# A change to a kernel

A Trainium2 kernel in raw Bass. Each change is traced through the code before it is run; then its result is given, and at the end why.

## The inputs

From the reference program:

~~~python
D_MODEL = 1024
BATCH = 1
SEQ = 1024
DEPTH = 1
D_MIX = D_MODEL
C_CONV = D_MIX // 2
V_HEAD = 64
N_HEADS = (D_MIX - C_CONV) // V_HEAD
QK_NOPE = 64
QK_ROPE = 32
QK_HEAD = QK_NOPE + QK_ROPE
Q_LORA = D_MODEL // 4
KV_LORA = D_MODEL // 8
CONV_K = 31
CONV_PAD = CONV_K // 2
D_FF = 256 * ((8 * D_MODEL // 3 + 255) // 256)
N_MOD = 9
W_IN_COLS = 2 * C_CONV + Q_LORA + KV_LORA + QK_ROPE
ROPE_THETA = 10000.0
Q_BLOCK = 128
EPS = 1e-6
kernel_name = "hybrid_conv_mla_macaron_adaln_encoder"
_drawn_inputs = setup_inputs
def setup_inputs(seed: int = 0) -> dict:
    key = jax.random.key(seed)
    ks = jax.random.split(key, 24)
    def w(k, shape, fan_in):
        return jax.random.normal(k, shape, jnp.float32) * (fan_in ** -0.5)
    def gain(k, shape):
        return 1.0 + 0.01 * jax.random.normal(k, shape, jnp.float32)
    def bias(k, shape):
        return 0.01 * jax.random.normal(k, shape, jnp.float32)
    L = DEPTH
    return {
        "x": jax.random.normal(ks[0], (BATCH, SEQ, D_MODEL), jnp.float32),
        "c": jax.random.normal(ks[1], (BATCH, D_MODEL), jnp.float32),
        "positions": jnp.broadcast_to(jnp.arange(SEQ, dtype=jnp.int32), (BATCH, SEQ)),
        "w_ada": w(ks[2], (L, D_MODEL, N_MOD * D_MODEL), D_MODEL),
        "b_ada": bias(ks[3], (L, N_MOD * D_MODEL)),
        "ffn1_wg": w(ks[4], (L, D_MODEL, D_FF), D_MODEL),
        "ffn1_wu": w(ks[5], (L, D_MODEL, D_FF), D_MODEL),
        "ffn1_wd": w(ks[6], (L, D_FF, D_MODEL), D_FF),
        "w_in": w(ks[7], (L, D_MODEL, W_IN_COLS), D_MODEL),
        "g_q_lat": gain(ks[8], (L, Q_LORA)),
        "g_kv_lat": gain(ks[9], (L, KV_LORA)),
        "w_q_up": w(ks[10], (L, Q_LORA, N_HEADS * QK_HEAD), Q_LORA),
        "w_kv_up": w(ks[11], (L, KV_LORA, N_HEADS * (QK_NOPE + V_HEAD)), KV_LORA),
        "g_q_head": gain(ks[12], (L, QK_HEAD)),
        "g_k_head": gain(ks[13], (L, QK_HEAD)),
        "conv_w": w(ks[14], (L, CONV_K, 1, C_CONV), CONV_K),
        "conv_b": bias(ks[15], (L, C_CONV)),
        "g_conv_ln": gain(ks[16], (L, C_CONV)),
        "b_conv_ln": bias(ks[17], (L, C_CONV)),
        "w_out": w(ks[18], (L, D_MIX, D_MODEL), D_MIX),
        "ffn2_wg": w(ks[19], (L, D_MODEL, D_FF), D_MODEL),
        "ffn2_wu": w(ks[20], (L, D_MODEL, D_FF), D_MODEL),
        "ffn2_wd": w(ks[21], (L, D_FF, D_MODEL), D_FF),
        "g_final": gain(ks[22], (L, D_MODEL)),
    }
def setup_inputs(seed=0):
    import zlib
    import numpy as np
    out = dict(_drawn_inputs(seed))
    spreads = {}
    factors = {'b_ada': 4.855,
     'g_q_lat': 8.0,
     'g_kv_lat': 8.0,
     'g_q_head': 8.0,
     'g_k_head': 8.0,
     'conv_b': 8.0,
     'g_conv_ln': 8.0,
     'b_conv_ln': 8.0,
     'g_final': 5.628}
    for name, (base, spread) in spreads.items():
        noise = np.random.default_rng([zlib.crc32(name.encode()), seed]).standard_normal(out[name].shape)
        drawn = base * np.exp(spread * noise) if base else spread * noise
        out[name] = __import__('jax').numpy.asarray(drawn.astype(out[name].dtype))
    for name, factor in factors.items():
        out[name] = (out[name] * factor).astype(out[name].dtype)
    return out
~~~

## The kernel

This version passes the check below. Parts that the changes do not touch are left out, as marked.

~~~python
from contextlib import ExitStack
import numpy as np
import concourse.bass as bass
from concourse import mybir
from concourse.alu_op_type import AluOpType as ALU
ACT = mybir.ActivationFunctionType
AX_X = mybir.AxisListType.X
F32 = mybir.dt.float32
F32R = mybir.dt.float32r
I32 = mybir.dt.int32
P = 128
HALF = 512
# ... lines 13 to 15 left out
def build(nc, A, out):
    D = A["x"].shape[2]
    S = A["x"].shape[1]
    FF = A["ffn1_wg"].shape[2]
    KC = D // P
# ... lines 21 to 35 left out
    N_MOD = A["w_ada"].shape[2] // D
    SH1, S1, G1, SHM, SMX, GM, SH2, S2, G2 = range(N_MOD)
# ... lines 38 to 50 left out
    with ExitStack() as ctx:
        def sem(name):
            return ctx.enter_context(nc.semaphore(name))
        def region(size, *variants):
            made = []
            for v in variants:
                with ExitStack() as inner:
                    used = 0
                    for name, shape, dt in v:
                        used += int(np.prod(shape[1:])) * 4
                        made.append(inner.enter_context(nc.sbuf_tensor(name, shape, dt)))
                    assert used <= size, (v, used, size)
            ctx.enter_context(nc.sbuf_tensor(f"region_{made[0].name}", [P, size // 4], F32))
            return made
        def sb(name, shape, dt=F32):
            return ctx.enter_context(nc.sbuf_tensor(name, shape, dt))
        KB = 1024
        ident = sb("ident", [P, P])
        ones = sb("ones", [P, P])
        CC = CH // P
        V_BADA, V_C = 0, N_MOD * KC
# ... lines 72 to 74 left out
        NV = V_GKV + KVL // P
        vect = sb("vect", [P, NV])
        silu_c = sb("silu_c", [P, KC])
        modc = sb("modc", [P, N_MOD * KC])
# ... lines 79 to 85 left out
        HC = KC // 2
        FORM = [P, 2, HC, HALF]
# ... lines 88 to 105 left out
        W1, ring, PX, PW, E0, E1, sq, rt = region(
            32 * KB, [("W1", [P, CPG, 2, 2, KC, P], F32R)],
            [("ring", [P, 8, 2, HC, P], F32R)],
# ... lines 109 to 113 left out
        PT, R3m, XS, _xs4, ada_first, _xs5, third_c, T2, T3, wl, czh, czl, qkT, _x4, mixT = region(
            32 * KB, [("PT", [P, 2, 2, 2, HALF], F32R), ("R3m", [P, NT, HALF], F32)], [("XS", [P, NT, D], F32)],
            [("_xs4", [P, THALF, D], F32), ("ada_first", [P, KC, 2, 2 * P], F32)],
            [("_xs5", [P, THALF, D], F32), ("third_c", [P, HC, 2, 3 * P], F32)],
# ... lines 118 to 123 left out
        def block_rows(st, c):
            if st < 2:
                return (ada_first, ada_wide)[st][:, c]
            of, first = (third_a, 0) if c < 2 else (third_b, 2) if c < HC else (third_c, HC)
            return of[:, c - first]
        BLOCK_KC = ((0, 1), (2, 3, 4), (5, 6, 7))
# ... lines 130 to 141 left out
        ada_raw, ada_acc, grow, _r8, third_b, B12, adat, lata, cwr, posr, posf, posc, zz, pp, gm_row = region(
            16 * KB, [("ada_raw", [P, 2, D], F32), ("ada_acc", [P, D], F32), ("grow", [P, D], F32)],
# ... lines 144 to 149 left out
            [("pp", [P, 2, S], F32), ("gm_row", [P, D], F32)])
        tmp = sb("tmp", [P, 2, HALF])
        ps = ctx.enter_context(nc.psum_tensor("ps", [P, 8, HALF], F32))
        MISC = 7
# ... lines 154 to 156 left out
        consts = sem("consts")
        vec_tr = sem("vec_tr")
        vec_ok = sem("vec_ok")
        silu_ok = sem("silu_ok")
        ada01_in = [[sem(f"ada_block{st}_in{half}") for half in range(2)] for st in range(3)]
        first_step, first_sum, first_col = sem("first_step"), sem("first_sum"), sem("first_col")
        acc_used = sem("acc_used")
# ... lines 164 to 170 stand in the diff
        h_dram = nc.dram_tensor("h_saved_rows", (P, NT, D), F32).ap()
        class Sems:
            pass
        sumsq, mean_sq, rms_inv, scaled = sem("sumsq"), sem("mean_sq"), sem("rms_inv"), sem("scaled")
        turned, modulated, x_hi, x_lo = sem("turned"), sem("modulated"), sem("x_hi"), sem("x_lo")
        class Norm:
            def __init__(self, before, banks, forms):
# ... lines 178 to 180 left out
                self.t_forms = before // 2 * 4 * HC
# ... lines 182 to 185 left out
            def place(self, u):
                h, i = divmod(u, KC)
                return h, i, i // 2 + HC * (i % 2) if self.forms and h == 1 else i
            def cut(self, h, kc):
                i = kc if h == 0 or not self.forms else 2 * (kc % HC) + kc // HC
# ... lines 191 to 235 left out
        ns[2].aside = grow[:]
# ... lines 237 to 276 left out
        def act_hi_gu(e, f, g, c, gate_free, ms=(0, 1)):
            for m in ms:
                raw = (rawg, rawu)[m]
                e.wait_ge(*(f.g_in, f.u_in)[m](g * 16 + 16))
                if m == 0 and gate_free is not None:
                    e.wait_ge(*f.gu_mm(gate_free))
                e.activation(W1[:, c, m, HI], raw[:, :, c * P:(c + 1) * P], ACT.Copy).then_inc(f.gu_hi.sem, 1)
# ... lines 284 to 293 left out
        def x_form(h, kc, xx):
            return ((B11, B21), (B12, B22))[h][kc // HC][:, xx, kc % HC]
        def pe_gateup(e, f, n, g, first=False, after={}, ahead=KC, x_at=x_old, bank_free=None):
            for s, (c, h) in enumerate(FIRST_STEPS if first else STEPS):
                if not (first and s < 2):
                    e.wait_ge(*f.mul(g * 4 + s - 1))
                for m in range(2):
                    e.wait_ge(*f.gu_lo(g * (2 * CPG) + (2 * c + m + 1)))
                    bank = 2 * (s % 2) + m
                    if bank_free is not None and s < 2:
# ... lines 304 to 347 left out
        def quadrant(M, c, j):
            return (rawg, rawu)[M % 2][:, j * HC:(j + 1) * HC, c * P:(c + 1) * P]
        def summed(n):
            return sums[:, n].rearrange("p (k j) -> p k j", j=P)
        def left_source(M, k):
            return {K_P1: (quadrant(M, 0, 0), 0), K_P2: (quadrant(M, 0, 1), 0), K_P3: (summed(2), 3), K_P6: (summed(1), 2),
                    K_P7: (summed(3), 4), K_P5: (summed(0), 1), K_P4: (quadrant(M, 1, 1), 0)}[k]
        def wait_raw(e, f, M):
            e.wait_ge(*(f.g_in, f.u_in)[M % 2](16 * (M // 2 + 1)))
        def dve_first_sum(e, f, n, s):
            a11, a12, a21, a22 = (quadrant(FIRST_M, c, j) for c in range(2) for j in range(2))
            a, b, op, need = ((a21, a22, ALU.add, 0), (summed(0), a11, ALU.subtract, 1), (a12, summed(1), ALU.subtract, 2),
                              (a11, a21, ALU.subtract, 0))[s]
            if s == 0:
                wait_raw(e, f, FIRST_M)
                e.wait_ge(t_lo, n.t_forms + 2 * HC)
            if need:
                e.wait_ge(*f.w_sum(need))
            e.tensor_tensor(summed(s), a, b, op).then_inc(f.w_sum.sem, 1)
        def pool_sums(e, f, n, M):
            a11, a12, a21, a22 = (quadrant(M, c, j) for c in range(2) for j in range(2))
            wait_raw(e, f, M)
            e.wait_ge(t_lo, n.t_forms + 2 * HC)
            done = (M - FIRST_M) * 4
            for s, (a, b, op, need, freed) in enumerate(((a21, a22, ALU.add, 0, K_P5), (summed(0), a11, ALU.subtract, 1, K_P6),
                                                         (a12, summed(1), ALU.subtract, 2, K_P3),
# ... lines 374 to 378 left out
                e.tensor_tensor(summed(s), a, b, op).then_inc(f.w_sum.sem, 1)
        def act_left_hi(e, f, M, k):
# ... lines 381 to 389 left out
            e.activation(ring[:, n % RING, HI], src, ACT.Copy).then_inc(f.w_hi.sem, 1)
# ... lines 391 to 398 left out
        def pe_product(e, f, n, M, k):
            place = product(M, k) - 1
            e.wait_ge(*f.w_lo(place + 1))
            if M == FIRST_M:
# ... lines 403 to 406 left out
                elif k >= K_P6:
                    e.wait_ge(t_lo, n.t_forms + (2 * HC + 2 * (k - K_P6 + 1) if f is fs[0] else 4 * HC))
# ... lines 409 to 417 left out
        def act_first(e, f, M):
# ... lines 419 to 423 left out
            e.activation(tmp[:, M % 2], ps[:, product_bank(M, K_P1)], ACT.Copy).then_inc(f.w_first.sem, 1)
# ... lines 425 to 430 left out
        def dve_out(e, f, M, what):
# ... lines 432 to 436 left out
            def slot(what):
# ... lines 438 to 442 left out
                elif f is fs[0]:
                    e.wait_ge(t_lo, 4 * HC)
# ... lines 445 to 471 left out
        def pool_hidden_sums(e, f, n, g, parts):
            if g == 0:
# ... lines 474 to 476 left out
                e.wait_ge(t_lo, n.t_forms + 4 * HC)
# ... lines 478 to 567 left out
        def act_cut(e, f, n):
# ... lines 569 to 574 left out
            e.activation(pair(f, n)[:, 0, HI], left_raw(n), ACT.Copy).then_inc(f.cut_hi.sem, 1)
            wait_right(e, f, n)
            e.activation(pair(f, n)[:, 1, HI], right_raw(n), ACT.Copy).then_inc(f.cut_hi.sem, 1)
# ... lines 578 to 598 left out
        def act_p1(e, f, t):
            e.wait_ge(*f.step_mm(GROUPS))
            e.activation(ub(t), bank_of(J_P1, t), ACT.Copy).then_inc(f.p_first.sem, 1)
# ... lines 602 to 606 left out
        def dve_result(e, f, what, t):
# ... lines 608 to 634 left out
            else:
                place = {"C11": ob, "C12": ob, "C22": wb, "C21": ub}[what[:3]](t)
                h = int(what[2]) - 1
                cols = slice(h * HALF, (h + 1) * HALF)
                if what[3] == "*":
                    e.wait_ge(*f.p_out(p_made(what[:3], t)))
                    ins = e.tensor_tensor(place, place, grow[:, cols], ALU.mult)
                else:
# ... lines 643 to 646 left out
                    ins = e.tensor_tensor(H[:, tile, cols], H[:, tile, cols], place, ALU.add)
                    if what in ("C12+", "C21+"):
                        ins.then_inc(f.added.sem, 1)
                    elif f is fs[1] and what == "C22+" and tile == LAST_TILE:
# ... lines 651 to 694 left out
        def down_bank_free(e, f, j, t):
# ... lines 696 to 698 left out
            elif j == J_P2:
                if t == 0:
                    e.wait_ge(*f.w_out(out_made(LAST_M, "C21")))
                if t == 3:
                    e.wait_ge(mod_ok, N_MOD - 1)
# ... lines 704 to 729 left out
        def act_square(e, n, t):
# ... lines 731 to 733 left out
            e.activation(n.aside if aside else n.rows(t), H[:, t], ACT.Square, accum_out=stat[:, t:t + 1])\
                .then_inc(sumsq, 1)
        def act_scale_row(e, n, t):
            e.wait_ge(rms_inv, n.tiles + t + 1)
            e.activation(n.rows(t), H[:, t], ACT.Copy, scale=stat[:, 2 * NT + t:2 * NT + t + 1]).then_inc(scaled, 1)
        def act_norm(e, n, shift, scale, ready, before_unit, before_rows, before_second=None):
# ... lines 740 to 754 left out
            if before_second is not None:
# ... lines 756 to 759 left out
        def t_source(n, p):
            x = (sums, SG if n.tiles == 0 else late)[p // 2]
            return base[:, p], x[:, 2 * (p % 2)], x[:, 2 * (p % 2) + 1], base[:, HC + p]
# ... lines 763 to 772 left out
        def act_hi_t(e, n, p):
            for i, (to, src) in enumerate(zip(T_ORDER, t_source(n, p))):
                e.wait_ge(t_add, n.t_forms + 4 * p + i + 1)
                e.activation(to[:, HI, p], src, ACT.Copy).then_inc(t_hi, 1)
# ... lines 777 to 781 left out
        def act_hi_late(e, n, i):
            for p in (2, 3):
                e.wait_ge(t_add, n.t_forms + 4 * p + i + 1)
                e.activation(T_ORDER[i][:, HI, p], t_source(n, p)[i], ACT.Copy).then_inc(t_hi, 1)
        def dve_lo_late(e, n, place):
            i = BY_FORM[place]
            for a, p in enumerate((2, 3)):
                e.wait_ge(t_hi, n.t_forms + 2 * HC + 2 * place + a + 1)
# ... lines 790 to 799 left out
        def pe_turn_unit(e, n, u):
# ... lines 801 to 806 left out
            for j in range(THALF):
                mm = e.transpose(ps[:, banks[i % len(banks)], j * P:(j + 1) * P],
                                 n.rows(h * THALF + j)[:, kc * P:(kc + 1) * P], ident[:])
            mm.then_inc(turned, 1)
# ... lines 811 to 815 left out
        def act_modulate(e, n, shift, scale, u):
            h, i, kc = n.place(u)
            e.wait_ge(turned, n.units + u + 1)
            if not n.forms and u >= 2:
                e.wait_ge(x_lo, n.units + u - 1)
            e.activation(modulated_at(n, u), ps[:, n.banks[h][i % len(n.banks[h])]], ACT.Identity,
                         bias=modc[:, shift * KC + kc:shift * KC + kc + 1],
                         scale=modc[:, scale * KC + kc:scale * KC + kc + 1]).then_inc(modulated, 1)
# ... lines 824 to 832 left out
        def sp_ada_piece(e, v, kc):
            if v == G1 and kc < 2:
                e.wait_ge(*fs[0].gu_mm(4))
            else:
                e.wait_ge(ada_step, v * KC + kc - 1)
            e.dma_start(ada_raw[:, kc % 2], ada_d[:, kc, v * D:(v + 1) * D]).then_inc(ada_in[kc % 2], 16)
        def dve_ada_piece(e, v, kc, src=None):
            if src is None:
                src = ada_raw[:, kc % 2]
# ... lines 842 to 848 stand in the diff
                    e.wait_ge(acc_used, v)
                e.tensor_scalar(ada_acc[:], src, silu_c[:, kc:kc + 1], None, ALU.mult).then_inc(ada_step, 1)
            else:
                e.wait_ge(ada_step, v * KC + kc)
                e.scalar_tensor_tensor(out=ada_acc[:], in0=src, scalar=silu_c[:, kc:kc + 1], in1=ada_acc[:],
                                       op0=ALU.mult, op1=ALU.add).then_inc(ada_step, 1)
        BLOCKS = len(BLOCK_KC)
# ... lines 856 to 859 left out
        def dve_block_step(e, st, c):
            n = st * KC + c
            if c % HC == 0:
                e.wait_ge(ada01_in[st][c // HC], 64 if (st, c) == (2, 0) else 32)
# ... lines 864 to 872 left out
            if n == BLOCKS * KC - 1:
                ins.then_inc(ada_step, 2 * KC)
            else:
                ins.then_inc(first_step, 1)
        def pe_block_sum(e, st):
            if st < BLOCKS - 1:
                e.wait_ge(first_step, (st + 1) * KC)
            else:
                e.wait_ge(ada_step, 2 * KC)
            for v in range(2):
                for j, kc in enumerate(BLOCK_KC[st]):
                    at = (v * len(BLOCK_KC[st]) + j) * P
                    col = v * KC + kc
                    mm = e.matmul(ps[:, MISC, col:col + 1], acc_of(st)[:, at:at + P], ones[:, 0:1], start=True, stop=True)
            if st < BLOCKS - 1:
                mm.then_inc(first_sum, 1)
            else:
                mm.then_inc(acc_used, 2)
        def dve_block_column(e, st):
            if st < BLOCKS - 1:
                e.wait_ge(first_sum, st + 1)
            else:
                e.wait_ge(acc_used, 2)
            kcs = slice(BLOCK_KC[st][0], BLOCK_KC[st][-1] + 1)
            of_block = [x[:, 0:2 * KC].rearrange("p (v k) -> p v k", k=KC)[:, :, kcs] for x in (modc, ps[:, MISC], vect)]
            ins = e.tensor_tensor(*of_block, ALU.add)
            if st < BLOCKS - 1:
                ins.then_inc(first_col, 1)
            else:
                ins.then_inc(mod_ok, 2)
        def pe_gate1_half(e, h):
            if h == 0:
                e.wait_ge(ada_step, G1 * KC + KC)
                e.wait_ge(mod_ok, 2)
# ... lines 907 to 937 stand in the diff
            for h in range(2):
                e.tensor_copy(row[:, h * HALF:(h + 1) * HALF], ps[:, ROW_BANKS[h]]).then_inc(row_ok, 1)
        def dve_half_row(e, f):
            e.tensor_scalar(grow[:], grow[:], 0.5, None, ALU.mult).then_inc(f.row_half.sem, 1)
        def ada_of(f, g):
            v = G1 + g - 2
            return v if f is fs[0] and 2 <= g and v < N_MOD else None
        def made_in(f, g):
            return ada_of(f, g - 1)
# ... lines 947 to 949 left out
        def sp_ffn(e, f, w, rows):
            e.wait_ge(*f.gu_lo(2 * CPG))
            e.dma_start(rawg[:], w[0][:, :, GW:2 * GW]).then_inc(f.g_in.sem, 16)
            if f is fs[0]:
# ... lines 954 to 962 left out
            if f is fs[0]:
                e.wait_ge(*f.gu_mm(4))
                e.dma_start(grow[:], A["b_ada"][:, G1 * D:(G1 + 1) * D].broadcast_to([P, D])).then_inc(g1_in, 16)
            else:
                e.wait_ge(t_lo, 8 * HC)
                e.dma_start(rawu[:], w[1][:, :, GW:2 * GW]).then_inc(f.u_in.sem, 16)
            for g in range(1, GROUPS):
                v = ada_of(f, g)
                for m in range(2):
# ... lines 972 to 984 left out
                    pieces = ((0, 1, 2, 3, 4, 5), (6, 7))[m] if v is not None else ()
# ... lines 986 to 995 left out
                for kc in range(2) if ada_of(f, g + 1) is not None else ():
# ... lines 997 to 1042 left out
        def act_hi_x(e, n, u):
            h, i, kc = n.place(u)
            e.wait_ge(modulated, n.units + u + 1)
            e.activation(x_form(h, kc, HI), modulated_at(n, u), ACT.Copy).then_inc(x_hi, 1)
# ... lines 1047 to 1050 left out
        def act_start(e, f, n):
# ... lines 1052 to 1054 left out
            def weights(c, m):
                e.wait_ge(*(f.g_in, f.u_in)[m](16))
                e.activation(W1[:, c, m, HI], (rawg, rawu)[m][:, :, c * P:(c + 1) * P], ACT.Copy).then_inc(f.gu_hi.sem, 1)
            def units(several):
                for u, after in zip(several, several[1:] + (None,)):
                    if u == several[0]:
                        act_modulate(e, n, SH1, S1, u)
                    if after is not None:
                        act_modulate(e, n, SH1, S1, after)
                    act_hi_x(e, n, u)
            def block(st):
                if st < BLOCKS - 1:
                    e.wait_ge(first_col, st + 1)
                else:
                    e.wait_ge(mod_ok, 2)
# ... lines 1070 to 1103 left out
        def dve_start(e, f, n):
# ... lines 1105 to 1116 left out
            steps(0, 0, HC)
            e.wait_ge(vec_tr, 2)
            e.tensor_copy(vect[:, V_CB:NV], ps[:, REST_BANK, V_CB:NV]).then_inc(vec_ok, 1)
            e.wait_ge(small_in, FIRST_SMALL)
            e.tensor_scalar(gains[0:QK, 0:1], gains[0:QK, 0:1], float(QK) ** -0.5, None, ALU.mult).then_inc(vec_ok, 1)
            steps(0, HC, KC)
# ... lines 1123 to 1125 left out
            steps(1, 0, HC)
# ... lines 1127 to 1130 left out
            steps(1, HC, KC)
# ... lines 1132 to 1169 left out
        def pe_start(e, f, n):
# ... lines 1171 to 1189 left out
            def turn_second(i):
                if i == HC - 1:
                    e.wait_ge(mod_ok, 2)
                elif i < HC:
                    e.wait_ge(modulated, n.units + KC - 2 + i)
                pe_turn_unit(e, n, KC + i)
            for kc in range(2, KC):
                if kc == KC - 1:
                    for i in range(HC):
# ... lines 1199 to 1209 left out
            for c in range(CPG):
                for i in range(KC):
                    kc = n.place(KC + i)[2]
                    if c == 0:
                        if i + HC < KC:
                            turn_second(i + HC)
# ... lines 1216 to 1221 left out
        def act_ffn(e, f, n):
            if f is fs[1]:
                act_first_group(e, f, n)
            for M in range(FIRST_M, LAST_M + 1):
                gate = M % 2 == 0
                for k in range(PRODUCTS_OF):
                    if k == 0 and not gate:
# ... lines 1229 to 1234 stand in the diff
                        act_gate(e, f, M, "C22")
                        act_gate(e, f, M, "C12")
                    if M < LAST_M:
                        act_left_hi(e, f, M + 1, k)
                    elif k == PRODUCTS_OF - 1:
                        for n in range(4):
                            act_cut(e, f, n)
# ... lines 1242 to 1257 left out
                dve_lo_t(e, n, p)
            for k in range(K_P6, PRODUCTS_OF):
                dve_left_lo(e, f, FIRST_M, k)
        def dve_ffn(e, f, n):
            (dve_start_group if f is fs[0] else dve_first_group)(e, f, n)
            for M in range(FIRST_M, LAST_M + 1):
                g, m = divmod(M, 2)
# ... lines 1265 to 1284 stand in the diff
                    if k == 0 and M > FIRST_M:
                        dve_out(e, f, M - 1, "C21")
                    for what in ((), (), ("C11",), (), ("U2",), ("V",), ("C22", "W", "C12"))[k]:
                        dve_out(e, f, M, what)
                    if M < LAST_M:
# ... lines 1290 to 1295 stand in the diff
            e.wait_ge(*f.row_half(1))
        def pool_ffn(e, f, n):
            if f is fs[1]:
                pool_sums(e, f, n, FIRST_M)
            for M in range(FIRST_M, LAST_M + 1):
                if M < LAST_M:
                    pool_sums(e, f, n, M + 1)
                if M == FIRST_M:
# ... lines 1304 to 1314 left out
        def pe_ffn(e, f, n):
            for M in range(FIRST_M, LAST_M + 1):
                g, m = divmod(M, 2)
                made = made_in(f, g)
                for k in range(PRODUCTS_OF):
                    if f is fs[1] and M == ROW_M and product_bank(M, k) == ROW_BANKS[1]:
                        e.wait_ge(row_ok, 4)
# ... lines 1322 to 1332 stand in the diff
        def at(i, m):
            return (i + m // NU, m % NU)
        def pe_max(e, i, m, p, start=False):
            i, m = at(i, m)
            hp, h = divmod(m, NH)
            t = h * THALF + p
            if start:
# ... lines 1340 to 1351 left out
        def dve_max(e, i, m, p, start=False):
            i, m = at(i, m)
# ... lines 1354 to 1357 left out
        def pe_max_row(e, i, m, first=False):
            i, m = at(i, m)
# ... lines 1360 to 1366 left out
            for p in range(THALF):
                mm = e.transpose(ps[:, MISC, p * P:(p + 1) * P], negmax[:, m % 2, p:p + 1].broadcast_to([P, P]), ident[:])
            mm.then_inc(m_row, 1)
        def act_max(e, i, m):
            i, m = at(i, m)
            hp, h = divmod(m, NH)
            e.wait_ge(m_row, i * 4 + (m + 1))
            e.activation(qkT[QK:AUG, hp, 0, HI, h * HALF:(h + 1) * HALF], ps[0:1, MISC], ACT.Copy).then_inc(m_ok, 1)
# ... lines 1375 to 1404 left out
        def act_pv_copy(e, i, m):
# ... lines 1406 to 1408 left out
            e.activation(grow[:, 0:HALF], ps[:, 6], ACT.Copy).then_inc(pv_copied, 1)
        def dve_pv_recip(e, i, m, third):
# ... lines 1411 to 1413 left out
            e.reciprocal(grow[0:VH, HALF + a:HALF + b], grow[VH:2 * VH, a:b]).then_inc(pv_rec, 1)
        def dve_pv_scale(e, i, m):
# ... lines 1416 to 1419 left out
            e.tensor_tensor(dst, grow[0:VH, 0:HALF], grow[0:VH, HALF:D], ALU.mult).then_inc(pv_out, 1)
        def act_v(e, i, hp, first=False):
# ... lines 1422 to 1424 left out
            e.activation(vs[:, hp, :, 0:VH], vn[:, :, bass.ds(hd, 1), :].rearrange("p t a d -> p t (a d)"), ACT.Copy)\
                .then_inc(v_ok, 1)
        FIRST_HEAD = (0, 2, 1, 3)
        FIRST_BANKS = (3, 2, MISC, 6)
        def head_unit(n, first):
            return (FIRST_HEAD[n], FIRST_BANKS[n]) if first else (n, MISC)
        def pe_turn_head(e, i, hp, n, first=False):
# ... lines 1432 to 1439 left out
            for k in range(THALF):
                mm = e.transpose(ps[0:QK, bank, k * P:(k + 1) * P], slot[:, 1 - u // 2, (u % 2) * THALF + k], ident[:])
# ... lines 1442 to 1444 left out
        def act_head_unit(e, i, hp, n, first=False):
# ... lines 1446 to 1448 left out
            e.activation(qkT[0:QK, hp_, m, HI, tok], ps[0:QK, bank], ACT.Copy, scale=gains[0:QK, m:m + 1])\
# ... lines 1450 to 1460 left out
        def pool_inv_rms(e, t, heads=(0, NHD)):
# ... lines 1462 to 1464 left out
            r, ms, power = (of_heads(x, slice(t, t + 1), *heads)
                            for x in (rqk, qs, mhalf[:].unsqueeze(1).broadcast_to([P, NT, 2 * NHD])))
            e.tensor_tensor(r, ms, power, ALU.pow).then_inc(qk_rstd, 1)
        def pool_late_inv_rms(e, a, b, done):
            for t in range(LATE, NT):
                r, ms, power = (of_heads(x, slice(t, t + 1), a, b)
                                for x in (rqk, qs, mhalf[:].unsqueeze(1).broadcast_to([P, NT, 2 * NHD])))
# ... lines 1472 to 1475 left out
        def pool_slot_k(e, hd, tiles, r):
            n = tiles.stop - tiles.start
            e.tensor_tensor(slot[:, 1, tiles, 0:NOPE], kn[:, tiles, bass.ds(hd, 1), :].rearrange("p t a d -> p t (a d)"),
                            r.broadcast_to([P, n, NOPE]), ALU.mult)
            return e.tensor_tensor(slot[:, 1, tiles, NOPE:QK], kr[:, tiles], r.broadcast_to([P, n, ROPE]), ALU.mult)
        def pool_slot_q(e, hd, tiles, r):
            n = tiles.stop - tiles.start
            return e.tensor_tensor(slot[:, 0, tiles], qn[:, tiles, bass.ds(hd, 1), :].rearrange("p t a d -> p t (a d)"),
                                   r.broadcast_to([P, n, QK]), ALU.mult)
# ... lines 1485 to 1508 left out
        def act_prod(e, i, n, first):
# ... lines 1510 to 1512 left out
            e.activation(prod[:, n % 2], ac[:, c, bass.ds(i * TT + k, S)], ACT.Copy,
# ... lines 1514 to 1533 left out
        def dve_tap0(e, c, count):
            e.tensor_scalar(cv[:, c], ac[:, c, 0:S], cw[:, c, 0:1], vect[:, V_CB + c:V_CB + c + 1], ALU.mult, ALU.add)\
# ... lines 1536 to 1542 left out
        def pe_ln_mean(e, h):
# ... lines 1544 to 1549 left out
            e.matmul(ps[:, MISC], ones[:], pp[:, 0, h * HALF:(h + 1) * HALF], start=True, stop=True).then_inc(ln_mm, 1)
# ... lines 1551 to 1580 left out
        def act_ln_swish(e, h):
            tok = slice(h * HALF, (h + 1) * HALF)
            for c in range(CC):
                e.wait_ge(ln_dve, 3 + c)
                e.activation(cv[:, c, tok], cv[:, c, tok], ACT.Silu, bias=vect[:, V_LB + c:V_LB + c + 1],
                             scale=vect[:, V_LG + c:V_LG + c + 1]).then_inc(ln_act, 1)
        WO_HI_AT = {(1, 3): (0,), (2, 0): (1,), (2, 2): (2,), (3, 0): (3,), (3, 1): (4,), (3, 2): (5,)}
        WO_LO_AT = {(1, 3): (0,), (2, 0): (1,), (2, 2): (2,), (3, 0): (3,), (3, 1): (4,), (3, 2): (5,)}
        def pool_wo_scale(e, c):
            e.wait_ge(wo_in[c % 2], 16 * (c // 2 + 1))
            e.tensor_tensor(wor[:, c % 2], wor[:, c % 2], gm_row[:], ALU.mult).then_inc(wo_scaled, 1)
        def act_wo_hi(e, c):
# ... lines 1593 to 1599 left out
            e.activation(wo[:, c, HI], wor[:, c % 2], ACT.Copy).then_inc(wo_hi, 1)
# ... lines 1601 to 1620 left out
        def _(e):
# ... lines 1622 to 1663 left out
            e.wait_ge(mod_ok, N_MOD - 1)
# ... lines 1665 to 1672 left out
            for m, g in enumerate(("g_q_head", "g_k_head")):
                e.dma_start(grot[:, m], A[g][:, NOPE:QK].broadcast_to([P, ROPE])).then_inc(grot_in, 16)
# ... lines 1675 to 1698 left out
            def final_row(n):
                if n == 6 * GROUPS:
                    e.wait_ge(*f.cut_lo(2 * 5 * GROUPS))
                    e.dma_start(gfin, A["g_final"].broadcast_to([P, D])).then_inc(gfin_in, 16)
# ... lines 1703 to 1715 left out
        def _(e):
            e.memset(gains[:], 1.0)
            e.memset(vec[:], 0.0).then_inc(consts, 1)
            e.memset(ident[:], 0.0).then_inc(consts, 1)
# ... lines 1720 to 1722 left out
            e.memset(ones[:], 1.0).then_inc(consts, 1)
# ... lines 1724 to 1783 left out
        def _(e):
# ... lines 1785 to 1792 left out
            e.activation(silu_c[:], vect[:, V_C:V_C + KC], ACT.Silu).then_inc(silu_ok, 1)
# ... lines 1794 to 1800 left out
            def columns_made(u):
                if u == 0:
                    e.wait_ge(mod_ok, N_MOD + 1)
# ... lines 1804 to 1806 left out
            def mixer_starts(j, g):
# ... lines 1808 to 1822 left out
                elif j == J_P4 and g >= 7:
                    if g == 7:
                        e.wait_ge(mod_ok, N_MOD + 1)
# ... lines 1826 to 1846 left out
            for b in range(2):
                sigmoid(b)
                e.wait_ge(lat_in[b], 16)
                e.activation(wl[:, HI, :, b * NZ:(b + 1) * NZ], (lata, latb)[b][:], ACT.Copy).then_inc(wl_hi, 1)
# ... lines 1851 to 1857 left out
            for t in range(NT):
# ... lines 1859 to 1867 left out
                e.activation(tmp[:, 0, 0:QL], b[:, 0:QL], ACT.Square, accum_out=zstat[:, t:t + 1]).then_inc(z_sq, 1)
# ... lines 1869 to 1872 left out
            for v in range(6):
                e.wait_ge(z_turned, v + 1)
                c, h = divmod(v, 2)
                e.activation(CZ[HI][:, c, h * HALF:(h + 1) * HALF], ps[:, 4 + v % 3], ACT.Copy).then_inc(z_hi, 1)
            sigmoid(5)
            e.wait_ge(up_scaled, QL // P)
            e.activation(wq[:, HI], wqr[:, :, 0:NHD * QK], ACT.Copy).then_inc(up_hi, 1)
            e.wait_ge(up_scaled, QL // P + 1)
            e.activation(wkv[:, HI], wkr, ACT.Copy).then_inc(up_hi, 1)
# ... lines 1882 to 1885 left out
            for t in range(NT):
# ... lines 1887 to 1896 left out
                e.activation(qn[:, t].rearrange("p (b h) d -> p b (h d)", b=2), ps[:, b:b + 2, 0:NHD // 2 * QK], ACT.Copy,
                             scale=zstat[:, 4 * NT + t:4 * NT + t + 1]).then_inc(up_out, 1)
                kv = ps[:, b + 2:b + 4].rearrange("p b (h d) -> p (b h) d", d=NOPE + VH)
                e.activation(kn[:, t], kv[:, :, 0:NOPE], ACT.Copy, scale=zstat[:, 5 * NT + t:5 * NT + t + 1]).then_inc(kn_out, 1)
                e.activation(vn[:, t], kv[:, :, NOPE:NOPE + VH], ACT.Copy, scale=zstat[:, 5 * NT + t:5 * NT + t + 1])\
# ... lines 1902 to 1911 left out
            for u in range(4):
                act_head_unit(e, 0, 0, u, True)
                if u == 1:
                    e.activation(stat[:, 3 * NT:3 * NT + 1], ones[:, 0:1], ACT.Exp)
            e.activation(qkT[QK:AUG, :, 1, HI], ones[QK:AUG, 0:1].unsqueeze(2).broadcast_to([1, 2, S]), ACT.Copy).then_inc(k_ones, 1)
# ... lines 1917 to 1963 left out
            def final_square(t):
# ... lines 1965 to 1967 left out
                e.activation(XS[:, THALF + t % 2], H[:, t], ACT.Square, accum_out=stat[:, t:t + 1]).then_inc(sumsq, 1)
# ... lines 1969 to 1979 left out
            e.activation(XS[:, THALF + 1, HALF:D], H[:, LAST_TILE, HALF:D], ACT.Square, accum_out=stat[:, TAIL_SUM]).then_inc(tail_act, 1)
# ... lines 1981 to 1986 left out
            e.activation(XS[:, THALF + 1, 0:HALF], H[:, LAST_TILE, 0:HALF], ACT.Square, accum_out=stat[:, LAST_TILE:NT]).then_inc(sumsq, 1)
            e.wait_ge(tail_dve, TAIL_GAINED)
            e.wait_ge(rms_inv, FINAL + NT)
            e.activation(H[:, LAST_TILE, HALF:D], H[:, LAST_TILE, HALF:D], ACT.Copy, scale=stat[:, 2 * NT + LAST_TILE:3 * NT])\
                .then_inc(tail_act, 1)
        @block.vector
        def _(e):
            e.wait_ge(vec_tr, 1)
            e.tensor_copy(vect[:, 0:V_CB], ps[:, MISC, 0:V_CB]).then_inc(vec_ok, 2)
            e.wait_ge(vec_ok, 2)
            scale_cols = vect[:, S1 * KC:(S1 + 1) * KC]
# ... lines 1998 to 2003 left out
            e.wait_ge(mod_ok, N_MOD - 1)
            for v in (SMX, S2):
                e.tensor_scalar(modc[:, v * KC:(v + 1) * KC], modc[:, v * KC:(v + 1) * KC], 1.0, None, ALU.add)\
                    .then_inc(mod_ok, 1)
# ... lines 2008 to 2043 left out
            link(e.tensor_copy(posc[:], ps[:, MISC, 0:NT]))
            e.wait_ge(h_saved, 16 * NT)
            e.tensor_copy(cw[:, :, 0:CONV_K], ps[:, MISC, 64:64 + 32 * CC].rearrange("p (c k) -> p c k", k=32)[:, :, 0:CONV_K])\
# ... lines 2047 to 2049 left out
            link(e.tensor_tensor(trig[:, 0], posc[:].unsqueeze(2).broadcast_to([P, NT, ROPE]),
                                 trig[:, 2, 0:1].broadcast_to([P, NT, ROPE]), ALU.mult))
# ... lines 2052 to 2072 left out
            dve_tap0(e, 0, conv)
            dve_tap0(e, 1, conv)
            dve_conv(e, 1, 14)
            glu(4)
            for v in range(6):
                e.wait_ge(z_hi, v + 1)
                c, h = divmod(v, 2)
# ... lines 2080 to 2086 stand in the diff
                e.tensor_scalar(w, w, vect[:, V_GQ + c:V_GQ + c + 1], None, ALU.mult).then_inc(up_scaled, 1)
            e.wait_ge(up_in[1], 16)
            e.tensor_scalar(wkr, wkr, vect[:, V_GKV:V_GKV + 1], None, ALU.mult).then_inc(up_scaled, 1)
            glu(5)
            e.wait_ge(up_hi, 1)
            e.tensor_tensor(wq[:, LO], wqr[:, :, 0:NHD * QK], wq[:, HI].bitcast(F32), ALU.subtract).then_inc(up_lo, 1)
            e.wait_ge(up_hi, 2)
# ... lines 2094 to 2097 left out
            dve_row_copy(e, 0, gm_row)
# ... lines 2099 to 2109 left out
            link(e.tensor_tensor(kr[:], kr[:], grot[:, 1:2].broadcast_to([P, NT, ROPE]), ALU.mult))
# ... lines 2111 to 2117 left out
            def rotate_q(t, stage):
                rot = qn[:, t, :, NOPE:QK]
                pair = rot.rearrange("p h (s d) -> p h s d", s=2)
                by = [c[:, t:t + 1].unsqueeze(2).broadcast_to([P, NHD, 2, RH]) for c in (cos, sin)]
                to = [rt[:, 2 * n:2 * n + 2, t].rearrange("p s h d -> p h s d") for n in range(2)]
                if stage == 0:
                    e.tensor_tensor(rot, rot, grot[:, 0:1].broadcast_to([P, NHD, ROPE]), ALU.mult).then_inc(rot_step, 1)
# ... lines 2125 to 2132 left out
            for t in range(NT):
# ... lines 2134 to 2146 left out
                e.tensor_tensor(qs[:, t, NHD:2 * NHD], qs[:, t, NHD:2 * NHD], krs[:, t:t + 1].broadcast_to([P, NHD]),
# ... lines 2148 to 2158 left out
            def unit(i, m, first, last):
                for p in range(THALF):
# ... lines 2161 to 2167 left out
                    if last and m == 2 and p == 3:
                        dve_pv_recip(e, *at(i, m - 1), 2)
# ... lines 2170 to 2174 left out
                    if not (first and m < 2):
                        if p == 3:
                            dve_pv_scale(e, *at(i, m - 1))
                        elif not (last and m == 2 and p == 2):
                            dve_pv_recip(e, *at(i, m - 1), p)
# ... lines 2180 to 2248 left out
            def tail_ahead():
                t = THALF - 1
                e.wait_ge(*f.p_out(p_made("V", t)))
                e.tensor_tensor(ub(t), ub(t), grow[:, 0:HALF], ALU.mult).then_inc(tail_dve, 1)
# ... lines 2253 to 2256 left out
            def tail_rest():
# ... lines 2258 to 2260 left out
                e.tensor_tensor(ub(t), bank_of(J_P4, t), grow[:, 0:HALF], ALU.mult).then_inc(tail_dve, 1)
# ... lines 2262 to 2276 left out
        def _(e):
            e.wait_ge(consts, 5)
            e.wait_ge(vec_in, 16 * 2)
            e.transpose(ps[:, MISC, 0:V_CB], vec[0:V_CB], ident[0:V_CB, 0:V_CB]).then_inc(vec_tr, 1)
            e.wait_ge(small_in, FIRST_SMALL)
            e.transpose(ps[:, REST_BANK, 0:NV], vec[0:NV], ident[0:NV, 0:NV]).then_inc(vec_tr, 1)
# ... lines 2283 to 2298 left out
            def small_turns():
                e.wait_ge(small_in, FIRST_SMALL + 32)
                e.wait_ge(pos_ok, 1)
                for c in range(CC):
                    e.transpose(ps[:, MISC, 64 + 32 * c:64 + 32 * c + CONV_K], cwr[0:CONV_K, c * P:(c + 1) * P],
                                ident[0:CONV_K, 0:CONV_K])
                e.transpose(ps[:, MISC, 0:NT], posf[:], ident[0:NT, 0:NT]).then_inc(pos_ok, 1)
# ... lines 2306 to 2317 left out
            def turn_latents():
                e.wait_ge(z_sq, 2 * NT)
                for v in range(6):
                    c, h = divmod(v, 2)
                    if v >= 3:
                        e.wait_ge(z_lo, v - 2)
                    for k in range(THALF):
                        mm = e.transpose(ps[:, 4 + v % 3, k * P:(k + 1) * P], zz[:, h * THALF + k, c * P:(c + 1) * P],
                                         ident[:])
# ... lines 2327 to 2333 stand in the diff
                b = 4 * (t % 2)
                if t == 1:
                    e.wait_ge(row_ok, 2)
                if t >= 2:
                    e.wait_ge(up_out, 2 * t - 2)
                tok = slice(t * P, (t + 1) * P)
                for h in range(2):
# ... lines 2341 to 2418 left out
def kernel(**inputs):
# ... lines 2420 to 2423 left out
    for name in _INS:
        a = np.ascontiguousarray(inputs[name])
        arrays[f"in_{name}"] = a
        A[name] = nc.dram_tensor(f"in_{name}", a.shape, mybir.dt.from_np(a.dtype), kind="ExternalInput").ap()
# ... lines 2428 to 2431 left out
~~~

## The check

Each version is built for the chip and then run in the instruction-level simulator with its race detector on. The run must end, and the outputs must be finite and agree with the reference within bounds. A version can fail by a data race, a semaphore race, a deadlock, NaN or inf, wrong values, a read of memory that it has not written, or a refusal by the build. The simulator fills memory that was never written with NaN and refuses most reads of bytes that still belong to an earlier tile.

## Change 1, to the kernel above

~~~diff
--- before.py
+++ after.py
@@ -164,7 +164,7 @@
         col_half = sem("col_half")
         mod_ok = sem("mod_ok")
         ada_step = sem("ada_step")
-        row_src = sem("row_src")
+        ada_half = sem("ada_half")
         row_mm = sem("row_mm")
         row_ok = sem("row_ok")
         final_out = sem("final_out")
@@ -842,7 +842,7 @@
                 e.wait_ge(ada_in[kc % 2], (v - 2) * (16 * KC // 2) + (kc // 2) * 16 + 16)
             if kc == 0:
                 if not isinstance(v, int) or v > SHM:
-                    e.wait_ge(mod_ok, v - 1)
+                    e.wait_ge(acc_used, 2 * v - 2)
                 elif v == SHM:
                     e.wait_ge(col_half, 2)
                 elif v > 0:
@@ -907,31 +907,41 @@
             else:
                 e.wait_ge(col_half, h)
             e.matmul(ps[:, MISC], ones[:], ada_acc[:, h * HALF:(h + 1) * HALF], start=True, stop=True).then_inc(acc_used, 1)
-        def pe_ada_sum(e, v):
-            e.wait_ge(ada_step, v * KC + KC)
-            if v == SHM:
-                e.wait_ge(col_half, 2)
+        def pe_ada_turn(e, v, h):
+            if h == 0:
+                e.wait_ge(ada_step, v * KC + KC)
+                if v == SHM:
+                    e.wait_ge(col_half, 2)
+                else:
+                    e.wait_ge(mod_ok, v - 1)
             else:
-                e.wait_ge(mod_ok, v - 1)
-            for j in range(KC):
-                mm = e.matmul(ps[:, MISC, j:j + 1], ada_acc[:, j * P:(j + 1) * P], ones[:, 0:1], start=True, stop=True)
-            mm.then_inc(acc_used, 2)
+                e.wait_ge(ada_half, 2 * (v - SHM) + 1)
+            for j in range(HC):
+                at = (h * HC + j) * P
+                mm = e.transpose(ps[:, MISC, j * P:(j + 1) * P], ada_acc[:, at:at + P], ident[:])
+            mm.then_inc(acc_used, 1)
+        def act_ada_sum(e, v, h):
+            e.wait_ge(acc_used, 2 * v - 1 + h)
+            for j in range(HC):
+                col = v * KC + h * HC + j
+                turned = ps[:, MISC, j * P:(j + 1) * P]
+                summed = e.activation(turned, turned, ACT.Copy, accum_out=modc[:, col:col + 1])
+            summed.then_inc(ada_half, 1)
         def dve_ada_column(e, v):
-            e.wait_ge(acc_used, 2 * v)
+            e.wait_ge(ada_half, 2 * (v - SHM) + 2)
             cols = slice(v * KC, (v + 1) * KC)
-            e.tensor_tensor(modc[:, cols], ps[:, MISC, 0:KC], vect[:, cols], ALU.add).then_inc(mod_ok, 1)
+            e.tensor_tensor(modc[:, cols], modc[:, cols], vect[:, cols], ALU.add).then_inc(mod_ok, 1)
         def dve_gate1_row(e, h):
             e.wait_ge(acc_used, 2 * G1 + h - 1)
             half = grow[:, h * HALF:(h + 1) * HALF]
             e.tensor_tensor(half, ps[:, MISC], half, ALU.add).then_inc(col_half, 1)
-        def dve_row_diag(e, v, row=grow):
-            e.tensor_tensor(row[:].rearrange("p (k j) -> p k j", k=KC), ident[:].unsqueeze(1).broadcast_to([P, KC, P]),
-                            modc[:, v * KC:(v + 1) * KC].unsqueeze(2).broadcast_to([P, KC, P]), ALU.mult).then_inc(row_src, 1)
         ROW_BANKS = (MISC, 4)
-        def pe_row(e, r, row=grow):
-            e.wait_ge(row_src, r + 1)
+        def pe_row(e, v):
+            e.wait_ge(mod_ok, N_MOD - 1)
             for h in range(2):
-                mm = e.matmul(ps[:, ROW_BANKS[h]], ones[:], row[:, h * HALF:(h + 1) * HALF], start=True, stop=True)
+                for j in range(HC):
+                    col = v * KC + h * HC + j
+                    mm = e.transpose(ps[:, ROW_BANKS[h], j * P:(j + 1) * P], modc[:, col:col + 1].broadcast_to([P, P]), ident[:])
             mm.then_inc(row_mm, 1)
         def dve_row_copy(e, r, row=grow):
             e.wait_ge(row_mm, r + 1)
@@ -1229,6 +1239,8 @@
                         act_gate(e, f, M - 1, "C21")
                     if k == 1:
                         act_first(e, f, M)
+                    if gate and k in (1, 2) and made_in(f, M // 2) not in (None, G1):
+                        act_ada_sum(e, made_in(f, M // 2), k - 1)
                     if gate and k == 2:
                         act_gate(e, f, M, "C11")
                     if gate and k == 6:
@@ -1265,20 +1277,16 @@
                 pieces = {(0, 3): (0,), (0, 4): (1,), (0, 5): (2,), (0, 6): (3,), (1, 0): (4,), (1, 1): (5,), (1, 2): (6,),
                           (1, 3): (7,)} if ada_of(f, g) is not None else {}
                 for k in range(PRODUCTS_OF):
-                    made = made_in(f, g) if m == 0 and k in (1, 2, 3) else None
-                    if made == G1 and k < 3:
+                    made = made_in(f, g) if m == 0 and k < 6 else None
+                    if made == G1 and 0 < k < 3:
                         if k == 1:
                             e.wait_ge(g1_in, 16)
                         dve_gate1_row(e, k - 1)
                         if k == 2:
                             e.wait_ge(col_half, 2)
                             dve_half_row(e, f)
-                    elif made not in (None, G1) and k == 3:
-                        dve_ada_column(e, made)
                     if f is fs[1] and M == ROW_M:
-                        if k == 0:
-                            dve_row_diag(e, G2)
-                        elif k == 2:
+                        if k == 2:
                             dve_row_copy(e, 1)
                             e.wait_ge(row_ok, 4)
                             dve_half_row(e, f)
@@ -1290,6 +1298,8 @@
                         dve_left_lo(e, f, M + 1, k)
                     elif k >= 4:
                         dve_cut(e, f, k - 4)
+                    if made not in (None, G1) and k == 5:
+                        dve_ada_column(e, made)
                     for kc in pieces.get((m, k), ()):
                         dve_ada_piece(e, ada_of(f, g), kc)
             dve_out(e, f, LAST_M, "C21")
@@ -1322,11 +1332,11 @@
                     pe_product(e, f, n, M, k)
                     if m == 0 and k < 2 and made == G1:
                         pe_gate1_half(e, k)
-                    elif (m, k) == (0, 1) and made is not None:
-                        pe_ada_sum(e, made)
+                    elif m == 0 and k in (1, 2) and made not in (None, G1):
+                        pe_ada_turn(e, made, k - 1)
                     if f is fs[1] and M == ROW_M and k == 1:
                         e.wait_ge(*f.w_out(out_made(ROW_M - 1, "V")))
-                        pe_row(e, 1)
+                        pe_row(e, G2)
         NU = 2 * NH
         TURNS = NHD // 2
         AUG = QK + 1
@@ -2080,7 +2090,6 @@
                 tok = slice(h * HALF, (h + 1) * HALF)
                 e.tensor_tensor(CZ[LO][:, c, tok], ps[:, 4 + v % 3], CZ[HI][:, c, tok].bitcast(F32), ALU.subtract)\
                     .then_inc(z_lo, 1)
-            dve_row_diag(e, GM, gm_row)
             e.wait_ge(up_in[0], 16)
             for c in range(QL // P):
                 w = wqr[:, c, 0:NHD * QK]
@@ -2327,7 +2336,7 @@
                     mm.then_inc(z_turned, 1)
             pe_gateup(e, U, n, 1, after={0: turn_latents})
             e.wait_ge(z_lo, 6)
-            pe_row(e, 0, gm_row)
+            pe_row(e, GM)
             e.wait_ge(up_lo, 2)
             e.wait_ge(*U.mul(8))
             for t in range(NT):
~~~

### Trace

**Step 1. The diff, hunk by hunk.**
- Semaphore `row_src` goes and `ada_half` comes.
- `dve_ada_piece`, kc 0, v > SHM: the wait `mod_ok, v - 1` becomes `acc_used, 2 * v - 2`. It guards the write of `ada_acc`.
- `pe_ada_sum` becomes `pe_ada_turn` (4 transposes per half into bank MISC) plus `act_ada_sum` (ACT in place on MISC, `accum_out` into `modc`). `dve_ada_column` adds `vect` in SBUF. `dve_row_diag` goes. `pe_row` transposes broadcast `modc` columns into banks 7 and 4.
- `act_ffn`: sums at k = 1, 2 of gate M.
- `dve_ffn`: the column moves from k 3 to k 5, after `dve_left_lo`. The G2 diagonal goes.
- `pe_ffn`: turns after products k = 1, 2, and `pe_row(e, G2)`.
- Mixer: the GM diagonal on `gm_row` goes, and `pe_row(e, GM)` comes.

**Step 2. Sizes and arithmetic.** KC = 8, HC = 4, D_FF = 2816 and N_MOD = 9. Half h reads `ada_acc` columns h·512 to h·512+511 and fills MISC [128, 512], exactly 2 KiB. After the transpose, partition q of block j holds `ada_acc[p, (4h+j)·128+q]` over all p. The free-axis sum is the contraction over p that the old matmul with `ones` formed. It goes to column v·8+4h+j, the layout of the old `ps[:, MISC, j]`. Values agree.

**Step 3. Operand rules.** ACT may read and write PSUM with fp32, and `ps` is F32. The transposes have fp32 input and fp32 output in one bank. Does `accum_out` need clearing? `act_square` reuses the same `stat[:, t]` for several norms with no clear in its printed lines, and each `modc` column here is summed only once. The Trainium skill's ScalarE table page says the accumulator output adds fp32 results along the free dim, whichever function is used. Input and output are the same elements in the same order, one stream. Legal.

**Step 4. `acc_used` counts.** The block sum leaves 2. The G1 halves give 3 and 4. SHM (v = 3) turns give 5 and 6, v = 4 gives 7 and 8, and v = 8 gives 15 and 16. `act_ada_sum` waits 2v-1+h: 5, 6 for v = 3; 7, 8 for v = 4; 15, 16 for v = 8. All match. Only PE increments it.

**Step 5. Is `ada_acc` overwritten early?** Piece (v, 0) waits 2v-2. For v = 4 that is 6, after both SHM turns; for v = 8 it is 14, after both turns of v = 7. v = 3 keeps `col_half, 2`. Turn (v, 0) waits `ada_step` v·8+8, and no step of v+1 can come before both turns of v. Closed by `e.wait_ge(acc_used, 2 * v - 2)`.

**Step 6. Bank MISC in ffn1.** Turn (3, 0) waits `col_half` 2, after DVE read both G1 halves. Turn (v, 1) waits `ada_half` 2(v-3)+1: 1 for v = 3, 11 for v = 8. ACT's sums raise it to exactly that after half 0. The increment sits on the fourth activation; the queue of ScalarE is strict FIFO by the PSUM page of the Trainium skill, and it is the last of four accesses to the bank. Turn (4, 0) waits `mod_ok` 3, which `dve_ada_column(3)` raises after `ada_half` 2, so ACT's second half is done. No PE write meets an ACT access.

**Step 7. `modc` and `mod_ok`.** DVE's column waits `ada_half` 2(v-3)+2, from 2 to 12, then reads and rewrites the 8 columns in place. `mod_ok` is 2 after the blocks, then 3 to 8 for v = 3 to 8. That is N_MOD-1 = 8, as later waits expect; SMX and S2 make 10. `ada_of` gives v = g for g = 2 to 8, so `made` is v at g = v+1, last at g = 9, within GROUPS = 11. Columns SHM onward have no other writer at this time in the printed lines. The next use of MISC after v = 8 in the down phase has `e.wait_ge(mod_ok, N_MOD - 1)` at J_P2, t 3, and that covers ACT's accesses through `ada_half`.

**Step 8. Can PE, ACT and DVE lock?** Take M = 8, made = 3.
- PE does product (8,1) then turn 0. It needs `ada_step` 32, from DVE pieces of group 3, ending at (1, 3) of M = 7.
- ACT at k = 1 passes `act_first`, then sums half 0.
- PE does product (8,2), whose left operand was cut during M = 7, then turn 1 waits `ada_half` 1. ACT reaches that without any later PE product.
- DVE at k = 2 wants the lo part of (9,2), which needs ACT past its half-1 sum, hence PE past product (8,2). `dve_out` for C11 precedes that lo part, so DVE's frees up to there are made. The bank test of `pe_product` is in left-out lines.
- DVE at k = 3 waits `acc_used` 6 for piece (4,0), the same turn 1.
- DVE at k = 5 waits `ada_half` 2, which ACT gave before `act_left_hi(9, 3)`, which DVE has already consumed.

Could SP close a cycle? `sp_ada_piece` depends on `ada_step`, and DVE's piece now needs PE past k = 2 and ACT past k = 1. DVE at k = 3 has already consumed ACT's left parts of (9,0) to (9,2), so raw weights for M = 9 are present. No cycle appears.

**Step 9. DVE conditions.** `0 < k < 3` with made G1 keeps k = 1, 2 only. `made not in (None, G1) and k == 5` excludes G1. For fs[1], `made_in` is None, so ACT, PE and DVE all skip together.

**Step 10. `pe_row` values and waits.** The input is `modc[p]` repeated over 128 columns; its transpose has `modc[p]` at column p on every partition, the broadcast row. `pe_max_row` uses the same operand form. `mod_ok` 8 covers GM and G2 columns; SMX and S2 additions touch other columns. Did `row_src` also guard banks? For GM, PE still waits `z_lo, 6`: DVE has read banks 4 to 6 and, earlier in its queue, the `posc` and `cw` values in MISC. For G2, `w_out` of (ROW_M-1, "V") remains, a DVE event from far inside ffn2, later than attention's MISC readers in DVE order.

**Step 11. `gm_row` and `grow`.** Their first write in these places is now `dve_row_copy`, later on the same DVE queue than the removed diagonal, so older tenants (`zz`, the PV copies, the aside) are at least as finished. `row_mm` still goes 1, 2 and `row_ok` 2, 4. The copies fill both halves before a read, and `row_ok, 4` precedes the halving.

**Step 12. Weighing.** No fault was found. The riskiest new access is ACT's in-place use of MISC between PE's two turns, closed by `e.wait_ge(ada_half, 2 * (v - SHM) + 1)` and, for the next v, by `mod_ok, v - 1`. What remains is the left-out bank waits in `pe_product`, which could matter for the tighter interlock. The forecast is that the run ends with correct values.

Verdict before the run: it passes the check (chance of passing: 85 in 100).

### Result

The version passed the check. It also gave the right result on a Trainium2 chip.

## Why change 1 passed

A near version deadlocked:

~~~text
DeadlockException: Deadlock detected!
simulate(): machine quiescent with 33 timeline(s) still parked — deadlock:
  core 0 I-11362: parked on SemWait { wait: SyncWait { sync_type: semaphore, id: 152, ant_name: Some("ffn_w_out"), wait_mode: sem_ge_imm, wait_value: Some(48), wait_reg: None }, receive_overhead_ns: 29 }
  core 0 I-1411: parked on SemWait { wait: SyncWait { sync_type: semaphore, id: 149, ant_name: Some("ffn_w_lo"), wait_mode: sem_ge_imm, wait_value: Some(55), wait_reg: None }, receive_overhead_ns: 35 }
[cut]
~~~

From that version to this one:

~~~diff
--- before.py
+++ after.py
@@ -843,5 +843,5 @@
             if kc == 0:
                 if not isinstance(v, int) or v > SHM:
-                    e.wait_ge(mod_ok, v - 1)
+                    e.wait_ge(acc_used, 2 * v - 2)
                 elif v == SHM:
                     e.wait_ge(col_half, 2)
~~~

The easiest break is DVE's own order. `dve_ada_column` moved from k = 3 to k = 5, while the first piece of the next vector stays at `(0, 3): (0,)`. At M = 8 that piece is v = 4. With `e.wait_ge(mod_ok, v - 1)` it needs `mod_ok` 3, which only `dve_ada_column(e, 3)` raises, at k = 5, later in the same in-order queue. DVE then waits for its own later instruction. `e.wait_ge(acc_used, 2 * v - 2)` asks for 6 instead: PE's two turns of v = 3 have read `ada_acc`, which is all the overwrite needs. The second turn needs `ada_half` 1 from ACT, and nothing from DVE's k = 5.

The near version differs only in that wait. Its message shows waits on `ffn_w_out` 48 and `ffn_w_lo` 55, both raised by work that likely sits behind DVE's stop. If FIRST_M is 2 (its line is left out), 55 is the lo part for product (9, 5), which DVE makes at k = 5, beyond the stop. The printed lines do not name the waiting engines, and the park on `mod_ok` is likely among the cut ones. The old kernel kept the `mod_ok` wait safe by emitting the column at k = 3 before the pieces. The code decides the case.

The trace in hindsight. The forecast was right. Steps 5 and 8 decided it: 2v - 2 is 6 for v = 4, both turns of v = 3 release it, and the column's `ada_half` 2 comes from ACT at k = 2. Step 8 did not state that the former `mod_ok` wait would have needed the column now issued later by DVE itself, the fault the near run shows. The recounted values (`acc_used` 5 to 16, `ada_half` 2 to 12, `mod_ok` 3 to 8) hold. Steps 7, 8, 10 and 11 leaned partly on left-out bank waits and earlier tenants; the pass settles the doubt about `pe_product` for the simulator, and the chip run gave the right result.

To carry over. When an instruction that increments a semaphore moves later in an engine's queue, check every wait on that semaphore in the same queue between its old and new place. A wait that only protects a buffer need ask only for a count that shows the buffer's last readers and writers done, such as the count of readers that waited for the writers, and never for one raised later in the waiter's own queue.
